# A change to a kernel

A Trainium2 kernel in Tile. Each change is traced through the code before it is run; then its result is given, and at the end why.

## The inputs

From the reference program:

~~~python
D_MODEL = 1024
BATCH = 1
SEQ = 4096
DEPTH = 1
CTX_LEN = 256
GRID_W = 64
D_HGRN = 512
HGRN_HEADS = 4
HGRN_HEAD_DIM = D_HGRN // HGRN_HEADS
HGRN_CHUNK = 64
D_CONV = 512
CONV_WIDTH = 31
D_MIX = D_HGRN + D_CONV
SPLITS = [D_HGRN, 2 * D_HGRN, 3 * D_HGRN, 4 * D_HGRN, 5 * D_HGRN,
          5 * D_HGRN + D_CONV, 5 * D_HGRN + 2 * D_CONV]
D_IN = 5 * D_HGRN + 3 * D_CONV
EPS = 1e-6
kernel_name = "hymba_hgrn2_conformer_dit_block"
_first_inputs = setup_inputs
_narrow_inputs = setup_inputs
_drawn_inputs = setup_inputs
def setup_inputs(seed: int = 0) -> dict:
    key = jax.random.key(seed)
    ks = jax.random.split(key, 20)
    nrm = jax.random.normal
    f32 = jnp.float32
    return {
        "x": nrm(ks[0], (BATCH, SEQ, D_MODEL), f32),
        "c": nrm(ks[1], (BATCH, D_MODEL), f32),
        "ctx": nrm(ks[2], (BATCH, CTX_LEN, D_MODEL), f32),
        "c_ctx": nrm(ks[3], (D_MODEL,), f32),
        "norm_g": 1.0 + 0.02 * nrm(ks[4], (DEPTH, D_MODEL), f32),
        "w_mod": 0.5 * D_MODEL ** -0.5 * nrm(ks[5], (DEPTH, D_MODEL, 3 * D_MODEL), f32),
        "b_mod": 0.02 * nrm(ks[6], (DEPTH, 3 * D_MODEL), f32),
        "w_in": D_MODEL ** -0.5 * nrm(ks[7], (DEPTH, D_MODEL, D_IN), f32),
        "lb_logits": 0.5 * nrm(ks[8], (DEPTH + 1, 2, D_HGRN), f32),
        "hgrn_norm_g": 1.0 + 0.02 * nrm(ks[9], (DEPTH, D_HGRN), f32),
        "conv_w": CONV_WIDTH ** -0.5 * nrm(ks[10], (DEPTH, CONV_WIDTH, D_CONV), f32),
        "conv_b": 0.02 * nrm(ks[11], (DEPTH, D_CONV), f32),
        "conv_ln_g": 1.0 + 0.02 * nrm(ks[12], (DEPTH, D_CONV), f32),
        "conv_ln_b": 0.02 * nrm(ks[13], (DEPTH, D_CONV), f32),
        "w_out": D_MIX ** -0.5 * nrm(ks[14], (DEPTH, D_MIX, D_MODEL), f32),
        "final_norm_g": 1.0 + 0.02 * nrm(ks[15], (D_MODEL,), f32),
    }
def setup_inputs(seed=0):
    import zlib
    import numpy as np
    out = dict(_first_inputs(seed))
    spreads = {}
    factors = {'ctx': 8.0,
     'c_ctx': 8.0,
     'norm_g': 8.0,
     'b_mod': 3.95,
     'hgrn_norm_g': 28.505,
     'conv_b': 24.531,
     'conv_ln_g': 40.192,
     'conv_ln_b': 39.072,
     'final_norm_g': 8.283}
    for name, (base, spread) in spreads.items():
        noise = np.random.default_rng([zlib.crc32(name.encode()), seed]).standard_normal(out[name].shape)
        drawn = base * np.exp(spread * noise) if base else spread * noise
        out[name] = __import__('jax').numpy.asarray(drawn.astype(out[name].dtype))
    for name, factor in factors.items():
        out[name] = (out[name] * factor).astype(out[name].dtype)
    return out
def setup_inputs(seed=0):
    out = dict(_narrow_inputs(seed))
    wider = {'hgrn_norm_g': 4.59, 'conv_ln_g': 4.67, 'conv_ln_b': 4.64, 'final_norm_g': 3.25}
    for name, times in wider.items():
        mean = out[name].mean()
        out[name] = (mean + times * (out[name] - mean)).astype(out[name].dtype)
    return out
def setup_inputs(seed=0):
    import zlib
    import numpy as np
    out = dict(_drawn_inputs(seed))
    spreads = {}
    factors = {}
    for name, (base, spread) in spreads.items():
        noise = np.random.default_rng([zlib.crc32(name.encode()), seed]).standard_normal(out[name].shape)
        drawn = base * np.exp(spread * noise) if base else spread * noise
        out[name] = __import__('jax').numpy.asarray(drawn.astype(out[name].dtype))
    for name, factor in factors.items():
        out[name] = (out[name] * factor).astype(out[name].dtype)
    return out
~~~

## The kernel

This version passes the check below. Parts that the changes do not touch are left out, as marked.

~~~python
from contextlib import ExitStack
import concourse.bass as bass
from concourse import mybir
from concourse._compat import with_exitstack
from concourse.masks import make_identity
F16 = mybir.dt.float16
BF16 = mybir.dt.bfloat16
F32 = mybir.dt.float32
F32R = mybir.dt.float32r
I32 = mybir.dt.int32
U8 = mybir.dt.uint8
AF = mybir.ActivationFunctionType
ALU = mybir.AluOpType
AX = mybir.AxisListType
PSUM = bass.MemoryType.PSUM
DRAM = bass.MemoryType.DRAM
P = 128
D = 1024
KC = D // P
T = 4096
TB = 256
NB = T // TB
CTX = 256
NH = 4
GW = 64
TAPS = 31
HALF = TAPS // 2
H = P // 2
EPS = 1e-6
# ... lines 30 to 33 left out
R_NG, R_BM, R_LB, R_HG, R_CB, R_LG, R_LBI = 0, 8, 32, 48, 52, 56, 60
NROW = 64
def merge(*gens):
    runs = []
    for n, g in gens:
        runs.append([0, n, g])
    while runs:
        r = min(runs, key=lambda r: r[0] / r[1])
        try:
            next(r[2])
            r[0] += 1
        except StopIteration:
            runs.remove(r)
def chain(*gs):
    for g in gs:
        yield from g
# ... lines 50 to 53 left out
def idle(n):
    for _ in range(n):
        yield
def rsqrt(nc, pool, out, v, n, tag, eng=None):
    eng = eng or nc.gpsimd
    y, t, h = out, pool.tile([P, n], F32, tag=tag + "t", name=tag + "t"), v
    nc.vector.tensor_scalar(y.bitcast(I32), v.bitcast(I32), -0.5, float(0x5F3759DF), ALU.mult, ALU.add)
    if n == 1:
        h = pool.tile([P, n], F32, tag=tag + "h", name=tag + "h")
        eng.tensor_scalar(h, v, -0.5, 0.0, ALU.mult, ALU.add)
    for _ in range(3):
        if n == 1:
            eng.tensor_scalar(t, y, y, h, ALU.mult, ALU.mult)
            eng.tensor_scalar(y, t, 1.5, y, ALU.add, ALU.mult)
        else:
            eng.tensor_tensor(t, y, y, ALU.mult)
            eng.tensor_tensor(t, t, v, ALU.mult)
            eng.tensor_scalar(t, t, -0.5, 1.5, ALU.mult, ALU.add)
            eng.tensor_tensor(y, y, t, ALU.mult)
# ... lines 73 to 78 left out
):
    nc = tc.nc
    x, cx, out = x[0], cx[0], out[0]
    w_mod, w_in, w_out, conv_w = w_mod[0], w_in[0], w_out[0], conv_w[0]
    cp = ctx.enter_context(tc.tile_pool(name="cp", bufs=1))
    sm = ctx.enter_context(tc.tile_pool(name="sm", bufs=2))
    dr = ctx.enter_context(tc.tile_pool(name="dr", bufs=1, space=DRAM))
    ps_pr = ctx.enter_context(tc.tile_pool(name="ps_pr", bufs=2, space=PSUM))
    ps_tr = ctx.enter_context(tc.tile_pool(name="ps_tr", bufs=2, space=PSUM))
    ps_lv = ctx.enter_context(tc.tile_pool(name="ps_lv", bufs=2, space=PSUM))
# ... lines 89 to 91 left out
    ident = const([P, P], name="ident")
    make_identity(nc, ident)
    ones = const([P, P], name="ones")
    nc.vector.memset(ones, 1.0)
    vec = const([P, NROW], name="vec")
# ... lines 97 to 99 left out
    lbv = const([P, 2, NH], name="lbv")
    oml = const([P, 2, NH], name="oml")
    gv = const([P, 2, KC], name="gv")
    shv = const([P, 2, KC], name="shv")
    ra = const([P, 2], name="ra")
    es = const([P, 2, 8], name="es")
    aTd = [dr.tile([P, 2, KC, TB], F16, tag=f"aTd{b}", name=f"aTd{b}") for b in range(NB)]
    opd = [dr.tile([P, NH * P], F32, tag=f"opd{g}", name=f"opd{g}") for g in range(T // P)]
    qbd = [dr.tile([P, NH * P], F32, tag=f"qbd{g}", name=f"qbd{g}") for g in range(T // P)]
    ubd = [dr.tile([P, NH * P], F32, tag=f"ubd{g}", name=f"ubd{g}") for g in range(T // P)]
# ... lines 110 to 115 stand in the diff
        e = sm.tile([P, 2], F32, tag="expo", name="expo")[:, 0 : ssq.shape[1]]
        nc.vector.tensor_scalar(e, ssq, 2.0 ** -80, None, ALU.max)
        ei = e.bitcast(I32)
        nc.vector.tensor_scalar(ei, ei, 24, 23, ALU.logical_shift_right, ALU.logical_shift_left)
        nc.vector.tensor_scalar(out_r, e, 2.0 ** 64, None, ALU.mult)
        nc.vector.reciprocal(out_s, out_r)
        nc.vector.tensor_scalar(out_s, out_s, 2.0 ** 14, None, ALU.mult)
    sc2 = const([P, KC, 2], name="sc2")
    rwall = const([P, 8, 2], name="rwall")
    def group_scale(ssq, g):
        with tc.high_priority():
            tot = sm.tile([P, 1], F32, tag="tot", name="tot")
            nc.vector.tensor_reduce(tot, ssq, AX.X, ALU.add)
            pb = ps_lv.tile([P, 512], F32, tag="lv", name="pb")
            nc.tensor.matmul(pb[:, 0:1], ones, tot, start=True, stop=True)
            rw = rwall[:, g, :]
            tot2 = sm.tile([P, 1], F32, tag="tot2", name="tot2")
# ... lines 133 to 137 left out
    def split_chunk(hi, lo, st, g, dve=False):
        rw = rwall[:, g, 0:1]
        if dve:
            nc.vector.tensor_scalar(hi, st, rw, None, ALU.mult)
        else:
            nc.scalar.activation(hi, st, AF.Copy, scale=rw)
        nc.vector.scalar_tensor_tensor(lo, st, rw, hi, ALU.mult, ALU.subtract)
    def win_rows(g, k, n):
        return w_in[k * P : (k + n) * P, 512 * g : 512 * g + 512].rearrange("(k p) n -> p k n", p=P)
    wp = ctx.enter_context(tc.tile_pool(name="wp", bufs=1))
    e1 = ctx.enter_context(tc.tile_pool(name="e1", bufs=1))
    with ExitStack() as s1:
        W = {g: wp.tile([P, 2, KC, 512], F16, tag=f"w{g}", name=f"w{g}") for g in (G_ZF, G_V, G_U, G_UG)}
        pair = wp.tile([P, 2, 2, KC, 512], F16, tag="pair", name="pair")
        W[G_ZB], W[G_Q] = pair[:, 0], pair[:, 1]
        m1 = s1.enter_context(tc.tile_pool(name="m1", bufs=1))
        marks = {"sig": []}
        def after(ins):
            return tc.issue_after(ins.ins)
# ... lines 157 to 167 stand in the diff
            nc.vector.tensor_scalar(ssq, ssq, 1.0 / D, EPS, ALU.mult, ALU.add)
            rsqrt(nc, sm, r, ssq, 2, "xr")
            for i in range(2):
                nc.vector.tensor_scalar(xt[i], xt[i], r[:, i : i + 1], None, ALU.mult)
            yield
            for hf in range(2):
                if spread and hf:
                    A = e1.tile([P, 4, TB], F32, tag="f", name="A2", bufs=2)
                else:
                    A = e1.tile([P, 4, TB], F32, tag="A", name="A")
                for k2 in range(2):
                    if spread and hf:
                        ps = ps_o.tile([P, 2, TB], F32, tag="o", name="ps_x")
                    else:
                        ps = ps_tr.tile([P, 2, TB], F32, tag="tr", name="ps_x")
                    for kk in range(2):
                        k = hf * 4 + k2 * 2 + kk
                        for i in range(2):
                            nc.tensor.transpose(ps[:, kk, i * P : (i + 1) * P], xt[i][:, k * P : (k + 1) * P], ident)
                    for kk in range(2):
                        k = hf * 4 + k2 * 2 + kk
                        nc.scalar.activation(A[:, k2 * 2 + kk, :], ps[:, kk, :], AF.Identity,
                                             scale=gv[:, which, k : k + 1], bias=shv[:, which, k : k + 1])
                    yield
                sl = slice(hf * 4, hf * 4 + 4)
                nc.vector.tensor_copy(aT[:, 0, sl, :], A)
# ... lines 194 to 199 stand in the diff
            for j in range(2):
                n = 0
                for wi, ai in PASSES:
                    for k in range(KC):
                        nc.tensor.matmul(ps[:, j, :], w[:, wi, k, (ct + j) * P : (ct + j + 1) * P], aT[:, ai, k, :],
# ... lines 205 to 208 left out
        def proj_v(which, aT, vt, i):
            pv = ps_pr.tile([P, 512], F32, tag="pr", name="pv")
            n = 0
            for wi, ai in PASSES:
                for k in range(KC):
                    nc.tensor.matmul(pv, aT[:, ai, k, i * P : (i + 1) * P], W[G_V][:, wi, k, :], start=n == 0, stop=n == 23)
# ... lines 215 to 217 left out
            nc.scalar.activation(vt, pv, AF.Copy, scale=es[:, which, G_V : G_V + 1])
            yield
        def proj_f(which, aT, fts):
            for d, g in ((0, G_ZF), (1, G_ZB)):
                for ct in (0, 2):
                    ps = ps_pr.tile([P, 2, TB], F32, tag="pr", name="ps_z")
                    yield from proj_cm(ps, W[g], aT, ct)
# ... lines 225 to 237 stand in the diff
        S = 512
        def raw(g):
            return W[g].rearrange("p a k n -> p (a k n)").bitcast(F32).rearrange("p (k n) -> p k n", n=512)
        def new_X():
# ... lines 242 to 248 stand in the diff
        def load_w(g, parts, k=0):
            for t in parts:
                n = t.shape[1]
                nc.sync.dma_start(t, win_rows(g, k, n))
                k += n
        def halves(t, n=4):
            return [t[:, i : i + n, :] for i in range(0, t.shape[1], n)]
        def scale_w(g, parts):
            ssq = sm.tile([P, 8], F32, tag="ssq", name="ssq")
            k = 0
            for i, t in enumerate(parts):
                n = t.shape[1]
                nc.scalar.activation(W[g].bitcast(BF16)[:, 0, k : k + n, :], t, AF.Square, accum_out=ssq[:, i : i + 1])
                k += n
            group_scale(ssq[:, 0 : len(parts)], g)
# ... lines 264 to 270 left out
        rows = m1.tile([NROW, P], F32, tag="sg", name="rows")
        cols = m1.tile([16, P], F32, tag="KT", name="cols")
        cwr = m1.tile([TAPS, 512], F32, tag="yr", name="cwr")
        for r0, src in ((R_C, c[0]), (R_CC, c_ctx)):
            nc.sync.dma_start(cols[r0 : r0 + 8, :], src.rearrange("(r p) -> r p", p=P))
        MOD = (2, 3, 0, 1)
        mod_st = {2: halves(raw(G_UG)), 3: halves(raw(G_U)), 0: halves(raw(G_Q)), 1: [new_X(), new_X()]}
        def load_mod(j, n):
            for i in range(0, KC, n):
# ... lines 280 to 282 left out
        for r0, src in ((R_NG, norm_g[0]), (R_BM, b_mod[0]), (R_LB, lb_logits.rearrange("a b n -> (a b n)")),
                        (R_HG, hgrn_norm_g[0]), (R_CB, conv_b[0]), (R_LG, conv_ln_g[0]), (R_LBI, conv_ln_b[0])):
# ... lines 285 to 296 left out
        pv1 = ps_lv.tile([P, 512], F32, tag="lv", name="pv1")
# ... lines 298 to 303 left out
        pv0 = ps_lv.tile([P, 512], F32, tag="lv", name="pv0")
# ... lines 305 to 310 left out
        pc0 = ps_lv.tile([P, 512], F32, tag="lv", name="pc0")
# ... lines 312 to 326 left out
                pt = ps_lv.tile([P, 512], F32, tag="lv", name="pt")
# ... lines 328 to 331 left out
        tmp8 = const([P, 2, KC], name="tmp8")
        tmps = const([P, 2, KC], name="tmps")
# ... lines 334 to 336 left out
        with tc.high_priority():
            for i in range(2):
                nc.vector.tensor_tensor(shv[:, i, :], mcol[:, 0:8, i], vec[:, R_BM : R_BM + 8], ALU.add)
                nc.vector.tensor_tensor(gv[:, i, :], mcol[:, 8:16, i], vec[:, R_BM + 8 : R_BM + 16], ALU.add)
                nc.vector.scalar_tensor_tensor(gv[:, i, :], gv[:, i, :], 1.0, vec[:, R_NG : R_NG + 8], ALU.add, ALU.mult)
            nc.vector.tensor_tensor(tmp8, gv, gv, ALU.mult)
            nc.vector.tensor_tensor(tmps, shv, shv, ALU.mult)
            nc.vector.scalar_tensor_tensor(tmp8, tmp8, 1024.0, tmps, ALU.mult, ALU.add)
            nc.vector.tensor_scalar(tmp8, tmp8, 2.0, None, ALU.mult)
            nc.vector.tensor_reduce(bnd, tmp8, AX.X, ALU.add)
            pb0 = ps_lv.tile([P, 512], F32, tag="lv", name="pb0")
# ... lines 348 to 350 left out
            for i in (1, 0):
                nc.vector.tensor_scalar(gv[:, i, :], gv[:, i, :], ta[:, i : i + 1], None, ALU.mult)
                nc.vector.tensor_scalar(shv[:, i, :], shv[:, i, :], ta[:, i : i + 1], None, ALU.mult)
        evac_scale(G_ZF)
        with tc.high_priority():
            for _ in prep_ctx:
                pass
        load_w(G_ZB, raws[G_ZB])
        scale_w(G_ZB, raws[G_ZB])
        evac_scale(G_ZB)
# ... lines 361 to 366 stand in the diff
        load_w(G_V, raws[G_V])
        it = e1.tile([P, H], I32, tag="q", name="it", bufs=2)
        ip = e1.tile([P, H], I32, tag="q", name="ip", bufs=2)
        nc.gpsimd.iota(it, pattern=[[1, H]], base=0, channel_multiplier=0)
        nc.gpsimd.iota(ip, pattern=[[0, H]], base=0, channel_multiplier=1)
        nc.vector.tensor_scalar(ip, ip, H - 1, None, ALU.bitwise_and)
        nc.vector.tensor_tensor(it, it, ip, ALU.bitwise_xor)
        for li, h in enumerate(LEVELS):
            nc.vector.tensor_scalar(ip, it, li, None, ALU.logical_shift_right)
            nc.vector.tensor_scalar(masks[:, li, :], ip, 1, None, ALU.is_equal)
        def later_weights():
            for g in (G_V, G_Q, G_UG, G_U):
                if g != G_V:
                    raws[g] = halves(new_X(), 2) + halves(new_X(), 2) if g == G_Q else small_tiles()
# ... lines 381 to 387 stand in the diff
                evac_scale(g)
                yield from split_w(g, raws[g])
        N_LW = 4 + 4 + 8 + 8
        def new_f(gi):
            return e1.tile([P, 2, NH, P], F32, tag="f", name="f", bufs=2)
        def new_v():
            return m1.tile([P, NH, P], F32, tag="v", name="v", bufs=2)
        def double_f(ft, FL, h):
# ... lines 396 to 399 left out
            else:
                a = fap(FL, flo(h), [[508, 2], [2, n]])
                b = fap(FL, flo(h) + 1, [[508, 2], [2, n]])
            nc.vector.tensor_tensor(fap(FL, flo(2 * h), [[508, 2], [1, n]]), a, b, ALU.mult)
        def flo(h):
            return {2: 0, 4: 256, 8: 384, 16: 448, 32: 480, 64: 496, 128: 504}[h]
        def half(ft, FL, h, b):
# ... lines 407 to 409 left out
            return fap(FL, flo(h) + b, [[508, 2], [2, n], [0, h]])
        def xhalf(X, h, b, i0, step, cnt):
            n = S // (2 * h)
            dims = [[step, cnt], [2 * h, n]] + ([[1, h]] if h > 1 else [])
            return fap(X, i0 * S + b * h, dims)
        def keys_to_u(X, vt, d):
            pk = ps_tr.tile([P, NH, P], F32, tag="tr", name="pk")
            for hd in range(NH):
                nc.tensor.transpose(pk[:, hd, :], X[:, 3 * d, hd * P : (hd + 1) * P], ident)
            KT = m1.tile([P, NH, P], F32, tag="KT", name="KT", bufs=1)
# ... lines 420 to 427 left out
        def new_FL():
            return m1.tile([P, 2, 508], F32, tag="FL", name="FL", bufs=2)
# ... lines 430 to 439 left out
        def context_states(fc, vc):
            Xs, FLs = [], []
            for gi in range(2):
                X = new_X()
                nc.vector.tensor_scalar(fap(X, 0, [[3 * S, 2], [1, S]]), fc[gi].rearrange("p d h t -> p d (h t)"), -1.0, 1.0, ALU.mult, ALU.add)
                Xs.append(X)
                FLs.append(new_FL())
            h = 1
            while h < P:
                for gi in range(2):
                    X, FL = Xs[gi], FLs[gi]
                    for d in range(2):
                        n = S // (2 * h)
                        xa = xhalf(X, h, d, 3 * d, S, 1)
                        if h == 1:
                            fa = fap(fc[gi], d * S + (1 - d), [[0, 1], [2, n]])
                        else:
                            fa = fap(FL, d * 508 + flo(h) + (1 - d), [[0, 1], [2, n], [0, h]])
                        nc.vector.tensor_tensor(xa, xa, fa, ALU.mult)
                    double_f(fc[gi], FL, h)
                yield
                h *= 2
            f0, f1 = FLs[0][:, :, 504:508], FLs[1][:, :, 504:508]
            nc.vector.tensor_copy(s_f, keys_to_u(Xs[0], vc[0], 0))
            yield
            nc.vector.tensor_copy(s_b, keys_to_u(Xs[1], vc[1], 1))
            yield
            update(s_f, f1[:, 0, :], keys_to_u(Xs[1], vc[1], 0))
            yield
            update(s_b, f0[:, 1, :], keys_to_u(Xs[0], vc[0], 1))
            yield
        N_CST = 11
        def project_fq(aT, d):
            d["f"] = [new_f(0), new_f(1)]
            yield from proj_f(0, aT, d["f"])
            d["q"] = [e1.tile([P, NH, P], F32, tag="q", name="q", bufs=2) for _ in range(2)]
            for ct in (0, 2):
                ps = ps_pr.tile([P, 2, TB], F32, tag="pr", name="ps_q")
                yield from proj_cm(ps, W[G_Q], aT, ct)
                for gi in range(2):
                    nc.scalar.activation(d["q"][gi][:, ct : ct + 2, :], ps[:, :, gi * P : (gi + 1) * P], AF.Copy, scale=es[:, 0, G_Q : G_Q + 1])
                yield
        N_FQ = 12
# ... lines 483 to 507 left out
        def row_conv(b, d):
# ... lines 509 to 515 left out
            for j in range(TAPS):
# ... lines 517 to 519 left out
                lo, hi = max(0, -dl), min(GW, GW - dl)
# ... lines 521 to 527 left out
        N_CONV = 2 * TAPS
        def hgrn(b, d):
            fts, Xs, FLs = d["f"], [new_X(), new_X()], [new_FL(), new_FL()]
            SD = m1.tile([P, 2, NH, H], F32, tag="SD", name="SD", bufs=1)
            def scores(keys, queries):
                pl = ps_lv.tile([P, 2, NH, H], F32, tag="lv", name="pl")
# ... lines 534 to 539 left out
            for gi in range(2):
                X, q = Xs[gi], d["q"][gi]
# ... lines 542 to 546 left out
                kap = m1.tile([P, NH, P], F32, tag="km", name="kap", bufs=3)
                nc.vector.tensor_tensor(kap.rearrange("p h t -> p (h t)"), X[:, 0, :], X[:, 3, :], ALU.add)
                kaps.append(kap)
                if gi == 1:
                    pl = scores(kaps, lambda gi, hd, t0: d["q"][gi][:, hd, t0 : t0 + H])
                    nc.scalar.copy(SD, pl)
                yield
            for li, h in enumerate(LEVELS):
                n = S // (2 * h)
                kms = []
                for gi in range(2):
                    km = m1.tile([P, NH, P], F32, tag="km", name="km", bufs=3)
                    kd = [[2 * h, n], [h, 2]] + ([[1, h]] if h > 1 else [])
                    ks = [[2 * h, n], [3 * S + h, 2]] + ([[1, h]] if h > 1 else [])
                    nc.scalar.copy(fap(km, 0, kd), fap(Xs[gi], 0, ks))
                    kms.append(km)
                qs = [[2 * h, H // (2 * h)], [S + h, 2]] + ([[1, h]] if h > 1 else [])
                pl = scores(kms, lambda gi, hd, t0: fap(Xs[gi], S + hd * P + t0, qs))
                for gi in range(2):
                    f, X, FL = fts[gi], Xs[gi], FLs[gi]
                    xa, xb = xhalf(X, h, 0, 0, S, 2), xhalf(X, h, 1, 2, S, 2)
                    nc.vector.tensor_tensor(xa, xa, half(f, FL, h, 1), ALU.mult)
                    nc.vector.tensor_tensor(xb, xb, half(f, FL, h, 0), ALU.mult)
                    double_f(f, FL, h)
                    if gi == 1:
                        nc.vector.copy_predicated(SD, fap(masks, li * H, [[0, 2 * NH], [1, H]]), pl)
                    yield
            h = H
            pl = ps_lv.tile([P, 2, NH, H], F32, tag="lv", name="pl")
            for gi in range(2):
                for hd in range(NH):
# ... lines 578 to 591 stand in the diff
                double_f(f, FL, h)
                nc.sync.dma_start(qbd[g], X[:, 1, :])
# ... lines 594 to 600 stand in the diff
                for hd in range(NH):
                    nc.tensor.matmul(po[:, hd, :], SC[:, hd, :], v[:, hd, :], start=True, stop=False)
                    nc.tensor.matmul(po[:, hd, :], X[:, 2, hd * P : (hd + 1) * P], s_f[:, hd, :], start=False, stop=True)
                update(s_f, FL[:, 0, 504:508], pu)
                osb = m1.tile([P, NH, P], F32, tag="ub", name="osb", bufs=2)
                nc.scalar.copy(osb, po)
                nc.sync.dma_start(opd[g], osb.rearrange("p h t -> p (h t)"))
                yield
                pu = keys_to_u(X, v, 1)
                ub = m1.tile([P, NH, P], F32, tag="ub", name="ub", bufs=2)
                nc.scalar.copy(ub, pu)
                nc.sync.dma_start(ubd[g], ub.rearrange("p h t -> p (h t)"))
                yield
        N_HGRN = 22
# ... lines 615 to 628 stand in the diff
                pg = ps_o.tile([P, 512], F32, tag="o", name="pg")
                nc.tensor.matmul(pg, ones, acc[:, sl], start=True, stop=True)
                nc.vector.tensor_tensor(bt[:, sl], bt[:, sl], pg, ALU.add)
            nc.sync.dma_start(gtd, bt)
            yield
# ... lines 634 to 674 stand in the diff
            side[7 + i] = [split_wo(2 * i), split_wo(2 * i + 1)]
        W2, late = {}, {}
        def load_w2():
            def gate_w(g, old):
                W2[g] = wp.tile([P, 2, KC, 512], F16, tag=f"w{old}", name=f"w2_{g}")
                for i in range(4):
                    nc.sync.dma_start(W2[g][:, :, 2 * i : 2 * i + 2, :].rearrange("p a k n -> p a (k n)"), w2d[g][i])
            def columns(b):
                nc.sync.dma_start(late["gu"][:, :, b * TB : (b + 1) * TB], gud[b])
# ... lines 684 to 693 left out
            for n, old in ((0, G_U), (1, G_V)):
                W2[0, n] = wp.tile([P, KC, 512], F32R, tag=f"w{old}", name=f"wo0{n}")
                nc.gpsimd.dma_start(W2[0, n], wod[0][n])
                yield
        N_W2 = 9
        blk = [{} for _ in range(NB)]
        aTs = {0: aT0}
        cur = {}
# ... lines 702 to 708 stand in the diff
                nc.sync.dma_start(aTd[b], aTs[b])
            else:
                late["gu"] = wp.tile([P, 2, T], F32, tag="pair", name="gu_all")
                late["yc"] = e1.tile([P, 2, 4, TB], F32, tag="aT", name="ycs", bufs=2)
            gens = [(N_HGRN, hgrn(b, d)), (N_CONV * 5 // 4, chain(idle(N_CONV // 4), row_conv(b, d)))]
            proj = [project_uv(b, aTs[b], d)]
            n_proj = N_UV
            if b + 1 < NB:
                proj.append(project_fq(aTs[b + 1], blk[b + 1]))
                n_proj += N_FQ
            else:
                n_proj *= 2
            gens.append((n_proj, chain(*proj)))
            if b in side:
# ... lines 723 to 729 stand in the diff
    with ExitStack() as s2:
# ... lines 731 to 737 stand in the diff
        def gates(b, d):
            aT = d["aT"]
            d["ga"] = e1.tile([P, 2, 512], F32, tag="f", name="ga", bufs=2)
            for i in (1, 0):
                ps = ps_pr.tile([P, 512], F32, tag="pr", name="ps_ga")
                n = 0
                for wi, ai in PASSES:
                    for k in range(KC):
                        nc.tensor.matmul(ps, aT[:, ai, k, i * P : (i + 1) * P], Wa[:, wi, k, :], start=n == 0, stop=n == 23)
# ... lines 747 to 749 left out
                nc.scalar.activation(d["ga"][:, i, :], ps, AF.Silu, scale=es[:, 0, G_GA : G_GA + 1])
            d["gb"] = []
            for ct in (0, 2):
                ps = ps_pr.tile([P, 2, TB], F32, tag="pr", name="ps_gb")
                for j in range(2):
                    n = 0
                    for wi, ai in PASSES:
                        for k in range(KC):
                            nc.tensor.matmul(ps[:, j, :], Wb[:, wi, k, (ct + j) * P : (ct + j + 1) * P], aT[:, ai, k, :],
# ... lines 759 to 762 left out
                if b % 2:
                    gb = e1.tile([P, 2, TB], F32, tag="q", name="gb", bufs=2)
                else:
                    gb = e1.tile([P, 2, TB], F32, tag=f"gu{2 - ct // 2}", name="gb")
                nc.scalar.activation(gb, ps, AF.Silu, scale=es[:, 0, G_GB : G_GB + 1])
                d["gb"].append(gb)
        N_GATE = 14
        def col_conv(b, d):
# ... lines 771 to 774 left out
            r0 = b * TB // GW
            nr = TB // GW
            for i in range(2):
                nc.vector.tensor_scalar(yc[:, 2 + i, :], gu_all[:, i, b * TB : (b + 1) * TB], convw[:, 2 + i, HALF : HALF + 1],
                                        vec[:, R_CB + 2 + i : R_CB + 3 + i], ALU.mult, ALU.add)
            yield
            for j in range(TAPS):
                dl = j - HALF
                lo, hi = max(r0, -dl), min(r0 + nr, GW - dl)
                if dl == 0:
                    continue
                for i in range(2):
                    if lo < hi:
                        ya = yc[:, 2 + i, (lo - r0) * GW : (hi - r0) * GW]
                        nc.vector.scalar_tensor_tensor(ya, gu_all[:, i, (lo + dl) * GW : (hi + dl) * GW], convw[:, 2 + i, j : j + 1],
                                                       ya, ALU.mult, ALU.add)
                    yield
        N_COL = 2 * TAPS - 1
        def load_group2(g, d):
            op = ops[:, g % 2]
            nc.sync.dma_start(op.rearrange("p h t -> p (h t)"), opd[g])
            qb = m2.tile([P, NH, P], F32, tag="qb", name="qb", bufs=1)
            nc.sync.dma_start(qb.rearrange("p h t -> p (h t)"), qbd[g])
            ub = m2.tile([P, NH, P], F32, tag="ub", name="ub", bufs=1)
            nc.sync.dma_start(ub.rearrange("p h t -> p (h t)"), ubd[g])
            d[g] = (op, ub, qb)
        def group_in(g, d):
            gi = g % 2
# ... lines 803 to 809 stand in the diff
                nc.tensor.matmul(pi[:, hd, :], qb[:, hd, :], s_b[:, hd, :], start=True, stop=True)
            nc.vector.tensor_tensor(op, pi, op, ALU.add)
            for hd in range(NH):
                nc.vector.scalar_tensor_tensor(s_b[:, hd, :], s_b[:, hd, :], fb_all[:, g, hd : hd + 1], ub[:, hd, :], ALU.mult, ALU.add)
            yield
            ps = ps_tr.tile([P, 512], F32, tag="tr", name="ps_c")
            for j in range(4):
                nc.tensor.transpose(ps[:, j * P : (j + 1) * P], yc[:, j, tk], ident)
            bs = sm.tile([P, 6], F32, tag="bs", name="bs")
            ba = sm.tile([P, 2], F32, tag="ba", name="ba")
            nc.vector.bn_stats(bs, ps)
            nc.vector.bn_aggr(ba, bs)
            nc.vector.tensor_scalar(ba[:, 1:2], ba[:, 1:2], EPS, None, ALU.add)
            r = sm.tile([P, 1], F32, tag="lnr", name="lnr")
            rsqrt(nc, sm, r, ba[:, 1:2], 1, "lnr")
            nm = sm.tile([P, 1], F32, tag="lnm", name="lnm")
            nc.gpsimd.tensor_tensor(nm, ba[:, 0:1], r, ALU.mult)
            nc.gpsimd.tensor_scalar(nm, nm, -1.0, 0.0, ALU.mult, ALU.add)
            yn = e1.tile([P, NH, P], F32, tag="gu0", name="yn")
# ... lines 829 to 835 stand in the diff
            ro = sm.tile([P, NH], F32, tag="or", name="or")
            rsqrt(nc, sm, ro, sq, NH, "or")
            yield
            ps = ps_tr.tile([P, NH, P], F32, tag="tr", name="ps_d")
            for j in range(4):
                nc.tensor.transpose(ps[:, j, :], yn[:, j, :], ident)
            for j in range(4):
                nc.scalar.activation(yn[:, j, :], ps[:, j, :], AF.Silu, scale=vec[:, R_LG + j : R_LG + j + 1],
                                     bias=vec[:, R_LBI + j : R_LBI + j + 1])
            yield
            for hd in range(NH):
                nc.scalar.activation(op[:, hd, :], op[:, hd, :], AF.Copy, scale=ro[:, hd : hd + 1])
            nc.vector.tensor_tensor(op, op, d["ga"][:, gi, :].rearrange("p (h t) -> p h t", t=P), ALU.mult)
# ... lines 849 to 851 left out
            yh = m2.tile([P, 2, NH, P], F32R, tag="yh", name="yh", bufs=2)
            yl = m2.tile([P, 2, NH, P], F32R, tag="yl", name="yl", bufs=2)
            nc.scalar.copy(yh[:, 1], yn)
            nc.vector.tensor_tensor(yl[:, 1], yn, yh[:, 1].bitcast(F32), ALU.subtract)
            yield
            ps = ps_tr.tile([P, NH, P], F32, tag="tr", name="ps_o")
            for hd in range(NH):
                nc.tensor.transpose(ps[:, hd, :], op[:, hd, :], ident)
            nc.scalar.copy(yh[:, 0], ps)
            nc.vector.tensor_tensor(yl[:, 0], ps, yh[:, 0].bitcast(F32), ALU.subtract)
            d["y", g] = (yh, yl, xt)
            yield
        N_IN = 7
        def group_out(g, d):
            yh, yl, h = d["y", g]
            hs = sm.tile([P, 2], F32, tag="hs", name="hs")
            for nh in range(2):
                sl = slice(nh * 512, nh * 512 + 512)
                py = ps_o.tile([P, 512], F32, tag="o", name="py")
                n = 0
                for y, wi in ((yh, 0), (yh, 1), (yl, 0)):
                    for k in range(KC):
                        nc.tensor.matmul(py, y[:, k // 4, k % 4, :], W2[wi, nh][:, k, :], start=n == 0, stop=n == 23)
                        n += 1
# ... lines 876 to 882 stand in the diff
            nc.vector.tensor_tensor(hv, hs[:, 0:1], hs[:, 1:2], ALU.add)
            nc.vector.tensor_scalar(hv, hv, 1.0 / D, EPS, ALU.mult, ALU.add)
            rsqrt(nc, sm, r, hv, 1, "hr")
            nc.vector.scalar_tensor_tensor(h, h, r, fng, ALU.mult, ALU.mult)
            nc.sync.dma_start(out[g * P : (g + 1) * P, :], h)
# ... lines 888 to 890 left out
        ds[NB - 1]["aT"] = aTs[NB - 1]
        merge((N_COL, col_conv(NB - 1, ds[NB - 1])), (N_GATE, gates(NB - 1, ds[NB - 1])))
        fng = e1.tile([P, D], F32, tag="A", name="fng")
        fg1 = final_norm_g.rearrange("(o n) -> o n", o=1)
        nc.sync.dma_start(fng, bass.AP(fg1.tensor, fg1.offset, [[0, P], [1, D]]))
        load_group2(NG - 1, ds[NB - 1])
        for n in range(2):
            W2[1, n] = m2.tile([P, KC, 512], F32R, tag=f"wo1{n}", name=f"wo1{n}")
            for k in range(0, KC, 4):
                nc.gpsimd.dma_start(W2[1, n][:, k : k + 4, :], wod[1][n][:, k : k + 4, :])
        pend = None
        for g in range(NG, -1, -1):
            gens = []
            if g < NG:
                gens.append((N_OUT, group_out(g, ds[g // 2])))
            if g > 0:
                if g > 1:
                    load_group2(g - 2, ds[(g - 2) // 2])
                gens.append((N_IN, group_in(g - 1, ds[(g - 1) // 2])))
# ... lines 910 to 922 left out
def kernel(**inputs):
# ... lines 924 to 930 left out
    for name in _INS:
        a = _np.ascontiguousarray(inputs[name])
        arrays[f"in_{name}_dram"] = a
        args.append(nc.dram_tensor(f"in_{name}_dram", a.shape, _mybir.dt.from_np(a.dtype), kind="ExternalInput").ap())
    for i, (shape, dtype) in enumerate(_OUTS):
        dt = _mybir.dt.from_np(_np.dtype(dtype))
        args.append(nc.dram_tensor(f"out_{i}_dram", shape, dt, kind="ExternalOutput").ap())
# ... lines 938 to 942 left out
~~~

## The check

Each version is built for the chip and then run in the instruction-level simulator with its race detector on. The run must end, and the outputs must be finite and agree with the reference within bounds. A version can fail by a data race, a semaphore race, a deadlock, NaN or inf, wrong values, a read of memory that it has not written, or a refusal by the build. The simulator fills memory that was never written with NaN and refuses most reads of bytes that still belong to an earlier tile. Tile gives a tile its slot at its first write; tiles of one tag take their slots in the order in which the code first writes them, while other ready work may be reordered; a deadlock over slots is found when the kernel is built. The race detector takes semaphore waits and drains, with what follows from them, as order. Queue order serves between TensorE's matmuls and transposes, except in the row-tile case below; on another engine it does not order a compute instruction's write after an earlier compute instruction's read, whatever the distance. It also counts as data races, when nothing orders them, two engines on one PSUM bank and 32-partition quadrant, reads included; two matmuls from different row tiles of one tiling mode into one bank and quadrant; and two Pool instructions in which different Q7 cores both read or both write the same 16 partitions, the cores being counted from each operand's start partition. A wait on an engine's compute instruction covers its earlier compute instructions. Most reads of SBUF or PSUM bytes last written under another tensor's name are refused, padding included.

## Change 1, to the kernel above

~~~diff
--- before.py
+++ after.py
@@ -110,6 +110,7 @@
     yrd = [dr.tile([P, 2, TB], F32, tag=f"yrd{b}", name=f"yrd{b}") for b in range(NB)]
     gud = [dr.tile([P, 2, TB], F32, tag=f"gud{b}", name=f"gud{b}") for b in range(NB)]
     gtd = dr.tile([P, D], F32, tag="gtd", name="gtd")
+    gsd = dr.tile([2, D], F32, tag="gsd", name="gsd")
     w2d = {g: [dr.tile([P, 2, 2 * 512], F16, tag=f"w2d{g}_{i}", name=f"w2d{g}_{i}") for i in range(4)] for g in (G_GA, G_GB)}
     wod = [[dr.tile([P, KC, 512], F32, tag=f"wod{i}_{n}", name=f"wod{i}_{n}") for n in range(2)] for i in range(2)]
     def exponent(out_s, out_r, ssq):
@@ -157,11 +158,11 @@
         def prep(src, r0, which, aT, spread=False):
             xt, ssq = [], sm.tile([P, 2], F32, tag="xssq", name="xssq")
             for i in range(2):
-                t = e1.tile([P, D], F32, tag="xt", name="xt", bufs=3)
+                t = e1.tile([P, D], F32, tag="xt", name="xt", bufs=2)
                 nc.sync.dma_start(t, src[r0 + i * P : r0 + (i + 1) * P, :])
                 xt.append(t)
             for i in range(2):
-                junk = e1.tile([P, D], BF16, tag="junk", name="junk")
+                junk = e1.tile([P, D], BF16, tag="A", name="junk")
                 nc.scalar.activation(junk, xt[i], AF.Square, accum_out=ssq[:, i : i + 1])
             yield
             r = sm.tile([P, 2], F32, tag="xr", name="xr")
@@ -194,6 +195,30 @@
                 marks["aT"] = nc.vector.tensor_tensor(aT[:, 1, sl, :], A, aT[:, 0, sl, :], ALU.subtract)
                 yield
         N_PREP = 8
+        def prep_rows(r0, aT):
+            for i in range(2):
+                t = e1.tile([P, D], F32, tag="xt", name="xt", bufs=2)
+                hl = e1.tile([P, 2, D], F16, tag="A", name="hl")
+                nc.sync.dma_start(t, x[r0 + i * P : r0 + (i + 1) * P, :])
+                yield
+                ssq = sm.tile([P, 1], F32, tag="xssq", name="xssq")
+                nc.scalar.activation(hl[:, 0, :].bitcast(BF16), t, AF.Square, accum_out=ssq)
+                nc.vector.tensor_scalar(ssq, ssq, 1.0 / D, EPS, ALU.mult, ALU.add)
+                r = sm.tile([P, 1], F32, tag="xr", name="xr")
+                rsqrt(nc, sm, r, ssq, 1, "xq")
+                yield
+                for sl in (slice(0, 512), slice(512, D)):
+                    ts = t[:, sl]
+                    nc.vector.scalar_tensor_tensor(ts, ts, r, gs[:, 0, sl], ALU.mult, ALU.mult)
+                    yield
+                    nc.vector.tensor_tensor(ts, ts, gs[:, 1, sl], ALU.add)
+                    nc.scalar.copy(hl[:, 0, sl], ts)
+                    yield
+                    nc.vector.tensor_tensor(hl[:, 1, sl], ts, hl[:, 0, sl], ALU.subtract)
+                    yield
+                for j in range(2):
+                    nc.sync.dma_start_transpose(aT[:, j, :, i * P : (i + 1) * P], hl[:, j, :])
+        N_ROWS = 16
         def new_aT():
             return e1.tile([P, 2, KC, TB], F16, tag="aT", name="aT", bufs=2)
         def proj_cm(ps, w, aT, ct):
@@ -225,13 +250,16 @@
                     for gi in range(2):
                         ins = nc.scalar.activation(fts[gi][:, d, ct : ct + 2, :], ps[:, :, gi * P : (gi + 1) * P],
                                                    AF.Sigmoid, scale=es[:, which, g : g + 1])
-                    if which:
-                        marks["sig"].append(ins)
+                    marks["sig"].append(ins)
                     for gi in range(2):
                         for j in range(2):
                             fa = fts[gi][:, d, ct + j, :]
-                            nc.vector.tensor_scalar(fa, fa, oml[:, d, ct + j : ct + j + 1], lbv[:, d, ct + j : ct + j + 1],
-                                                    ALU.mult, ALU.add)
+                            if gi:
+                                nc.scalar.activation(fa, fa, AF.Identity, scale=oml[:, d, ct + j : ct + j + 1],
+                                                     bias=lbv[:, d, ct + j : ct + j + 1])
+                            else:
+                                nc.vector.tensor_scalar(fa, fa, oml[:, d, ct + j : ct + j + 1], lbv[:, d, ct + j : ct + j + 1],
+                                                        ALU.mult, ALU.add)
                     yield
         masks = m1.tile([P, len(LEVELS), H], U8, name="masks")
         s_f = m1.tile([P, NH, P], F32, name="s_f")
@@ -242,7 +270,7 @@
             return m1.tile([P, 4, S], F32, tag="X", name="X", bufs=2)
         def small_tiles():
             res = []
-            for pool, tag, n, bufs in ((m1, "km", 3, 3), (e1, "gu0", 1, 1), (e1, "gu1", 1, 1), (e1, "gu2", 1, 1), (m1, "SC", 2, 2)):
+            for pool, tag, n, bufs in ((m1, "km", 3, 3), (e1, "gu0", 1, 1), (e1, "gu1", 1, 1), (e1, "gu2", 1, 1), (m1, "SC", 1, 1), (m1, "SD", 1, 1)):
                 for _ in range(n):
                     res.append(pool.tile([P, 1, 512], F32, tag=tag, name="raw", bufs=bufs))
             return res
@@ -361,6 +389,14 @@
         with after(marks["aT"]):
             for _ in split_w(G_ZB, raws[G_ZB]):
                 pass
+        gs = m1.tile([P, 2, D], F32, name="gs")
+        pgs = ps_lv.tile([P, 512], F32, tag="lv", name="pgs")
+        gsr = m1.tile([KC, 2, P], F32, tag="KT", name="gsr")
+        for i, t in enumerate((gv, shv)):
+            nc.tensor.transpose(pgs[0:KC, i * P : (i + 1) * P], t[:, 0, :], ident)
+        nc.vector.tensor_copy(gsr.rearrange("k a p -> k (a p)"), pgs[0:KC, 0 : 2 * P])
+        nc.sync.dma_start(gsd.rearrange("a (k p) -> k a p", p=P), gsr)
+        nc.sync.dma_start(gs, bass.AP(gsd.tensor, gsd.offset, [[0, P], [D, 2], [1, D]]))
         aT0 = new_aT()
         prep_x0 = prep(x, 0, 0, aT0)
         next(prep_x0)
@@ -381,7 +417,7 @@
                     load_w(g, raws[g])
                 i = {G_V: 0, G_Q: 1, G_UG: 2, G_U: 3}[g]
                 if i:
-                    with after(marks["sig"][i - 1]):
+                    with after(marks["sig"][-1]):
                         scale_w(g, raws[g])
                 else:
                     scale_w(g, raws[g])
@@ -578,14 +614,8 @@
                     lo, hi = slice(hd * P, hd * P + H), slice(hd * P + H, hd * P + P)
                     nc.tensor.matmul(pl[0:H, gi, hd, :], Xs[gi][:, 0, lo], Xs[gi][:, 2, hi], start=True, stop=True)
                     nc.tensor.matmul(pl[H:P, gi, hd, :], Xs[gi][:, 3, hi], Xs[gi][:, 1, lo], start=True, stop=True)
-            SCs = []
             for gi in range(2):
                 f, X, FL, g = fts[gi], Xs[gi], FLs[gi], 2 * b + gi
-                SC = m1.tile([P, NH, P], F32, tag="SC", name="SC", bufs=2)
-                for t0 in (0, H):
-                    nc.scalar.copy(SC[t0 : t0 + H, :, t0 : t0 + H], SD[t0 : t0 + H, gi])
-                    nc.scalar.copy(SC[t0 : t0 + H, :, H - t0 : P - t0], pl[t0 : t0 + H, gi])
-                SCs.append(SC)
                 xa, xb = xhalf(X, h, 0, 0, S, 2), xhalf(X, h, 1, 2, S, 2)
                 nc.vector.tensor_tensor(xa, xa, half(f, FL, h, 1), ALU.mult)
                 nc.vector.tensor_tensor(xb, xb, half(f, FL, h, 0), ALU.mult)
@@ -594,7 +624,11 @@
                 nc.vector.tensor_copy(fb_all[:, g, :], FL[:, 1, 504:508])
                 yield
             for gi in range(2):
-                X, FL, SC, v, g = Xs[gi], FLs[gi], SCs[gi], d["v"][gi], 2 * b + gi
+                X, FL, v, g = Xs[gi], FLs[gi], d["v"][gi], 2 * b + gi
+                SC = m1.tile([P, NH, P], F32, tag="SC", name="SC", bufs=1)
+                for t0 in (0, H):
+                    nc.scalar.copy(SC[t0 : t0 + H, :, t0 : t0 + H], SD[t0 : t0 + H, gi])
+                    nc.scalar.copy(SC[t0 : t0 + H, :, H - t0 : P - t0], pl[t0 : t0 + H, gi])
                 pu = keys_to_u(X, v, 0)
                 yield
                 po = ps_o.tile([P, NH, P], F32, tag="o", name="po")
@@ -615,14 +649,14 @@
         def gate_rows():
             acc = e1.tile([P, D], F32, tag="A", name="gacc")
             for k in range(KC):
-                t = e1.tile([P, D], F32, tag="xt", name="wmt", bufs=3)
+                t = e1.tile([P, D], F32, tag="xt", name="wmt", bufs=2)
                 nc.sync.dma_start(t, w_mod[k * P : (k + 1) * P, 2 * D : 3 * D])
                 if k == 0:
                     nc.vector.tensor_scalar(acc, t, sc2[:, k, 0:1], None, ALU.mult)
                 else:
                     nc.vector.scalar_tensor_tensor(acc, t, sc2[:, k, 0:1], acc, ALU.mult, ALU.add)
                 yield
-            bt = e1.tile([P, D], F32, tag="xt", name="bt", bufs=3)
+            bt = e1.tile([P, D], F32, tag="xt", name="bt", bufs=2)
             nc.sync.dma_start(bt, bass.AP(b_mod.tensor, b_mod.offset + 2 * D, [[0, P], [1, D]]))
             for j in range(2):
                 sl = slice(512 * j, 512 * j + 512)
@@ -634,41 +668,41 @@
         def scale_w2(g):
             ssq = sm.tile([P, 8], F32, tag="ssq", name="ssq")
             for i in range(4):
-                t = e1.tile([P, 2, 512], F32, tag="xt", name="wst", bufs=3)
+                t = e1.tile([P, 2, 512], F32, tag="xt", name="wst", bufs=2)
+                junk = e1.tile([P, 2, 512], BF16, tag="A", name="sqj")
                 nc.sync.dma_start(t, win_rows(g, 2 * i, 2))
                 yield
                 yield
-                junk = e1.tile([P, 2, 512], BF16, tag="junk", name="sqj")
                 nc.scalar.activation(junk, t, AF.Square, accum_out=ssq[:, i : i + 1])
                 yield
             group_scale(ssq[:, 0:4], g)
             evac_scale(g)
         def split_w2(g, i):
-            t = e1.tile([P, 2 * 512], F32, tag="xt", name="wst", bufs=3)
+            t = e1.tile([P, 2 * 512], F32, tag="xt", name="wst", bufs=2)
+            hl = e1.tile([P, 2, 2 * 512], F16, tag="A", name="hl")
             nc.sync.dma_start(t.rearrange("p (k n) -> p k n", n=512), win_rows(g, 2 * i, 2))
             yield
-            hl = e1.tile([P, 2, 2 * 512], F16, tag="A", name="hl")
             split_chunk(hl[:, 0, :], hl[:, 1, :], t, g)
             nc.sync.dma_start(w2d[g][i], hl)
             yield
         def split_wo(k):
-            gt = e1.tile([P, D], F32, tag="xt", name="gt", bufs=3)
-            nc.sync.dma_start(gt, gtd)
-            t = e1.tile([P, D], F32, tag="xt", name="wst", bufs=3)
-            nc.sync.dma_start(t, w_out[k * P : (k + 1) * P, :])
-            yield
-            if k < 4:
-                nc.vector.scalar_tensor_tensor(t, t, vec[:, R_HG + k : R_HG + k + 1], gt, ALU.mult, ALU.mult)
-            else:
-                nc.vector.tensor_tensor(t, t, gt, ALU.mult)
-            hi = e1.tile([P, D], F32R, tag="xt", name="hi", bufs=3)
-            lo = e1.tile([P, D], F32R, tag="A", name="lo")
-            nc.scalar.copy(hi, t)
-            nc.vector.tensor_tensor(lo, t, hi.bitcast(F32), ALU.subtract)
-            for i, y in ((0, hi), (1, lo)):
-                for n in range(2):
-                    nc.sync.dma_start(wod[i][n][:, k, :], y[:, 512 * n : 512 * n + 512].bitcast(F32))
-            yield
+            for n in range(2):
+                sl = slice(512 * n, 512 * n + 512)
+                gw = e1.tile([P, 2, 512], F32, tag="xt", name="gw", bufs=2)
+                hl = e1.tile([P, 2, 512], F32R, tag="A", name="hl")
+                nc.sync.dma_start(gw[:, 0, :], gtd[:, sl])
+                nc.sync.dma_start(gw[:, 1, :], w_out[k * P : (k + 1) * P, sl])
+                yield
+                w = gw[:, 1, :]
+                if k < 4:
+                    nc.vector.scalar_tensor_tensor(w, w, vec[:, R_HG + k : R_HG + k + 1], gw[:, 0, :], ALU.mult, ALU.mult)
+                else:
+                    nc.vector.tensor_tensor(w, w, gw[:, 0, :], ALU.mult)
+                nc.scalar.copy(hl[:, 0, :], w)
+                nc.vector.tensor_tensor(hl[:, 1, :], w, hl[:, 0, :].bitcast(F32), ALU.subtract)
+                for i in range(2):
+                    nc.sync.dma_start(wod[i][n][:, k, :], hl[:, i, :].bitcast(F32))
+                yield
         side = {1: [gate_rows()], 2: [scale_w2(G_GA), scale_w2(G_GB)]}
         for i in range(4):
             side[3 + i] = [split_w2(G_GA, i), split_w2(G_GB, i)]
@@ -702,7 +736,7 @@
         lw = later_weights()
         merge((N_CTX, context(cur)), (8, part(lw, 8)), (N_PREP, prep_x0))
         aTs[1] = new_aT()
-        merge((N_CST, context_states(*cur["c"])), (N_FQ, project_fq(aTs[0], blk[0])), (N_LW - 8, lw), (N_PREP, prep(x, TB, 0, aTs[1])))
+        merge((N_CST, context_states(*cur["c"])), (N_FQ, project_fq(aTs[0], blk[0])), (N_LW - 8, lw), (N_ROWS, prep_rows(TB, aTs[1])))
         for b in range(NB):
             d = blk[b]
             if b < NB - 1:
@@ -723,7 +757,7 @@
                 gens.append((26, chain(*side[b])))
             if b + 2 < NB:
                 aTs[b + 2] = new_aT()
-                gens.append((2 * N_PREP, chain(idle(N_PREP), prep(x, (b + 2) * TB, 0, aTs[b + 2]))))
+                gens.append((2 * N_ROWS, chain(idle(N_ROWS), prep_rows((b + 2) * TB, aTs[b + 2]))))
             if b == NB - 1:
                 gens.append((N_W2, load_w2()))
             merge(*gens)
@@ -731,7 +765,7 @@
         Wa, Wb = W2[G_GA], W2[G_GB]
         gu_all, ycs = late["gu"], late["yc"]
         m2 = s2.enter_context(tc.tile_pool(name="m2", bufs=1, reuse_waits="tile"))
-        ops = e1.tile([P, 2, NH, P], F32, tag="xt", name="ops", bufs=3)
+        ops = m2.tile([P, 2, NH, P], F32, name="ops")
         def load_block(b, d):
             d["aT"] = new_aT()
             nc.sync.dma_start(d["aT"], aTd[b])
@@ -803,7 +837,7 @@
             op, ub, qb = d[g]
             yc = d["yc"]
             tk = slice(gi * P, (gi + 1) * P)
-            xt = e1.tile([P, D], F32, tag="xt", name="xt", bufs=3)
+            xt = e1.tile([P, D], F32, tag="xt", name="xt", bufs=2)
             nc.sync.dma_start(xt, x[g * P : (g + 1) * P, :])
             pi = ps_lv.tile([P, NH, P], F32, tag="lv", name="pi")
             for hd in range(NH):
@@ -829,7 +863,7 @@
             nc.scalar.activation(yn.rearrange("p h t -> p (h t)"), ps, AF.Identity, scale=r, bias=nm)
             yield
             sq = sm.tile([P, NH], F32, tag="osq", name="osq")
-            junk = e1.tile([P, 512], BF16, tag="junk", name="jk")
+            junk = m2.tile([P, 512], BF16, tag="junk", name="jk")
             for hd in range(NH):
                 nc.scalar.activation(junk[:, 0:P], op[:, hd, :], AF.Square, accum_out=sq[:, hd : hd + 1])
             nc.vector.tensor_scalar(sq, sq, 1.0 / P, EPS, ALU.mult, ALU.add)
@@ -876,7 +910,7 @@
                         if n % 6 == 0:
                             yield
                 nc.vector.tensor_tensor(h[:, sl], py, h[:, sl], ALU.add)
-                junk = e1.tile([P, 512], BF16, tag="junk", name="jk")
+                junk = m2.tile([P, 512], BF16, tag="junk", name="jk")
                 nc.scalar.activation(junk, h[:, sl], AF.Square, accum_out=hs[:, nh : nh + 1])
             r = sm.tile([P, 1], F32, tag="hr", name="hr")
             hv = sm.tile([P, 1], F32, tag="hv", name="hv")
~~~

### Trace

1. Hunks in diff order.
 - `gsd`: new DRAM tile [2, 1024] F32.
 - `prep`: tag "xt" 3 to 2 slots; `junk` moves to tag "A".
 - `prep_rows`/`N_ROWS = 16`: tags "xt", "A", "xssq", "xr", new tags "xqt", "xqh"; DMA transposes into `aT`.
 - `proj_f`: every Sigmoid is marked; for gi=1 the affine step runs on ScalarE.
 - `small_tiles`: SC 2 becomes SC 1 plus SD 1.
 - `gs`, `pgs`, `gsr`: new m1 tile of 8 KiB, one "lv" bank, tag "KT".
 - `later_weights`: `marks["sig"][-1]`.
 - `hgrn`: SC is built in the last loop, with one slot.
 - `gate_rows`, `scale_w2`, `split_w2`, `split_wo`: two xt slots, scratch in "A".
 - Merges: `prep_rows` replaces `prep` for blocks 1 and up.
 - Phase 2: `ops` and `junk` move to m2, xt has two slots.

2. Space. In e1, xt loses 4096 bytes per partition and junk 2048, so -6144. In m1, `gs` adds 8192 and SC loses 2048, so +6144. In sm, xqt and xqh at 2 slots of 32 bytes add 128. Net phase 1 is +128 bytes. In phase 2, m2 gains 4096 (`ops`) and 1024 (`junk`) against e1's -6144. No tag "A" user exceeds 4096 bytes: `hl` F16 [2, 1024] is 4096, F32R [2, 512] is 4096. The full total cannot be formed from the printed lines; the growth is small.

3. Is `gs` the right vector in the right order? `t[:, 0, :]` is [128, 8]; its transpose goes to `pgs[0:8, i*128 : ...]`, columns 0 to 255. The copy reads exactly those. `gsr[k, a, p]` goes to `gsd` viewed as `a (k p) -> k a p`, so element d = 128k + p of row 0 is gv[p, 0, k]. The read `[[0, P], [D, 2], [1, D]]` repeats both rows on 128 partitions. The `ta` scaling of `gv` and `shv` stands earlier in the code, so the scaled values are taken. The tile is 2048 floats and the pattern reads 0 to 2047. The write and read of `gsd` meet in one Tile tensor, so the second DMA gets a semaphore wait. Closed.

4. `prep_rows` arithmetic. After Square with accumulation, `ssq` is scaled and `rsqrt` is called with n = 1: `h` = -v/2, t = y*y*h, y = (t + 1.5)*y, three times; a right Newton step. Then `ts*r*gs0`, plus `gs1`: the same as the old x*r, times gv, plus shv. Both old and new split into F16 high and F16 difference. The Square leaves BF16 junk in `hl[:, 0, :]`; does any of it reach the transpose? `nc.scalar.copy(hl[:, 0, sl], ts)` overwrites 0:512 and then 512:1024 before the subtract reads each. Both j halves are whole when the DMA is issued. Closed.

5. The transpose. `hl[:, j, :]` is [128 tokens, 1024]; the destination `aT[:, j, :, i*P : (i+1)*P]` is [128, 8, 128]. The wanted element is aT[p, j, k, t] = hl[t, j, 128k + p], the usual blocked reading of the transposed [1024, 128]. The dtype is 2-byte, the partition count is a multiple of 16, the destination is SBUF, and its start steps by 256 bytes, a multiple of 32. The DMA engines page of the Trainium skill allows the plain transpose only on SP or ACT and warns of two transposing streams in flight; all of these are issued from `nc.sync`, the only stream printed. How the builder maps the 3-D output is not stated; nothing printed contradicts the blocked reading.
 Four transposes (i = 0, 1; j = 0, 1) cover all 256 tokens and both halves.

6. Yields: per i there are 1 + 1 + 2*3 = 8, so 16, equal to `N_ROWS`. The last two transposes follow the last yield and run on the 17th `next`; `merge` runs each generator to StopIteration. The reader `project_fq(aTs[b + 1])` stands in a later merge than the writer. Closed.

7. Can "A" (one slot) and "xt" (two slots) lock? The danger is an "A" holder that needs further xt tiles. `acc` in `gate_rows` is one: it is held over 8 `wmt` tiles and `bt`. If `prep_rows` held both xt slots while its `hl` waited for `acc`, there would be a cycle. Block 1: `gate_rows` has 9 yields under weight 26, so its tail runs at 9/26 = 0.35. `prep_rows` stands behind `idle(16)` of 32, so its first DMA is at 0.5. `acc` is finished in the code before the first `t`. No cycle there.

8. Block 2: `scale_w2` makes 24 yields against weight 26 and overlaps `prep_rows`. Take t0, wst_a in xt and hl0 in A. The Square into `sqj` waits for hl0; hl0 needs only t0, `gs` and room in `aT`. The next xt tile takes whichever is freed. If `sqj` is written first, it needs only wst_a. No A holder asks for a new xt tile. Blocks 3 to 6 (`split_w2`) write `hl` after their xt tile, and blocks 7 to 10 (`split_wo`) write `hl` after `gw`; each side generator has one live xt tile, and `prep_rows` one. Closed.

9. Room in `aT`: two slots. aTs[b+2] waits for the readers of aTs[b], which in block b are `project_uv(b)` and the DMA to `aTd[b]`. The printed lines of neither use A or xt; the body of `project_uv` is left out. hl0 then holds A for longer, but only side work and the next `hl` of `prep_rows` wait for A. Closed as far as printed.

10. `prep` with two xt slots: `prep_ctx` is run out before `next(prep_x0)`, and both of its tiles fit. `junk` in A is written twice and released before `A` is first written. `prep_rows(TB)` starts in the merge after `prep_x0` ends. Whether the left-out `raws` lines use xt or A is not shown.

11. `marks["sig"][-1]`: G_Q's scale runs at the fifth step of 8 in the first merge, where the old code already indexed [0], so the list is non-empty. G_UG sees a context Sigmoid. G_U, at 8/16, sees a Sigmoid of block 0, which needs an "f" slot from `fc`. `fc` is last read at h = 1 in `context_states`, which needs the two X slots that `split_w(G_Q)` releases; none needs G_UG or G_U. The edge points backward and closes no cycle.

12. `proj_f` on ScalarE: `Identity` with [P,1] scale and bias gives f*oml + lbv. It is in place on one engine after Sigmoid; the read-after-write is tracked by Tile. Sigmoid and Identity need no special operand. Values are equal up to rounding.

13. `hgrn`: `pl` and `SD` now live into the second loop. "lv" has two banks; `pb` of `group_scale` can use the other. Writes to `SD` end in the level loop. SC for gi = 0 and 1: the four copies fill rows 0:64 and 64:128, both column halves, so no unwritten read. With one slot, gi = 1 waits for the gi = 0 matmuls, which depend on X, v, s_f and a `ps_o` bank, none of them on SC of gi = 1. `Xs` are scaled after the `pl` matmuls read them, and `pl` itself is unaffected. Does a third engine touch the bank of `pl`? While this last `pl` holds it, only TensorE writes it and then ScalarE reads it. Closed.

14. `small_tiles`: 3 + 1 + 1 + 1 + 1 + 1 = 8 tiles; SD is 2*4*64*4 = 2048 bytes, equal to [1, 512] F32. These are released by `split_w` before block 0's SD and SC.

15. `split_wo`: `gtd[:, sl]` and `w_out[..., sl]` fill both halves of `gw`; hi and lo go to `wod[0][n]` and `wod[1][n]`, column block n, as before. F32R is written by ScalarE copy and VectorE subtract, as engine-rounded values. Four yields per k, eight per block, under 26.

16. Phase 2: xt serves `group_out(g)` and `group_in(g-1)`, so two live tiles in two slots; `ops` no longer takes one. `ops` is loaded by `load_group2` before `group_in` reads it, under its own name. `junk` in m2 is ScalarE scratch, never read.

17. Weighing: the slot cycle of step 7 is avoided by a margin of 0.35 against 0.5, and the ordering edge of step 11 is backward. The riskiest new access is the transpose into `aT`, closed by `nc.sync.dma_start_transpose(aT[:, j, :, i * P : (i + 1) * P], hl[:, j, :])`, whose dtype, alignment and single stream fit the stated limits. What remains is 128 bytes of space growth and left-out lines. The forecast is that the version passes.

Verdict before the run: it passes the check (chance of passing: 76 in 100).

### Result

The version passed the check.

## Why change 1 passed

A near version deadlocked:

~~~text
DeadlockException: Deadlock detected!
Tile gu_all_16964 (needed by I-17508, InstDMACopy from kernel.py::715) is waiting for a slot of tag 'pair' of pool 'wp' (bufs=1); all of that tag's slots are held by pair_262.
Tile xt_4132 (needed by I-4133, InstDMACopy from kernel.py::202) is waiting for a slot of tag 'xt' (without tag= or offset=, a tile's tag is its name) of pool 'e1' (bufs=2); all of that tag's slots are held by wst_4093, xt_4130.
Tile km_4805 (needed by I-4806, InstTensorCopy from kernel.py::595) is waiting for a slot of tag 'km' (without tag= or offset=, a tile's tag is its name) of pool 'm1' (bufs=3); all of that tag's slots are held by kap_4694, kap_4756, km_4803.
[cut]
~~~

From that version to this one (the hunks that bear on the fault; 3 others are left out):

~~~diff
--- before.py
+++ after.py
@@ -197,28 +197,27 @@
         N_PREP = 8
         def prep_rows(r0, aT):
-            xt, ssq = [], sm.tile([P, 2], F32, tag="xssq", name="xssq")
             for i in range(2):
                 t = e1.tile([P, D], F32, tag="xt", name="xt", bufs=2)
+                hl = e1.tile([P, 2, D], F16, tag="A", name="hl")
                 nc.sync.dma_start(t, x[r0 + i * P : r0 + (i + 1) * P, :])
-                xt.append(t)
-            for i in range(2):
-                junk = e1.tile([P, D], BF16, tag="A", name="junk")
-                nc.scalar.activation(junk, xt[i], AF.Square, accum_out=ssq[:, i : i + 1])
-            yield
-            r = sm.tile([P, 2], F32, tag="xr", name="xr")
-            nc.vector.tensor_scalar(ssq, ssq, 1.0 / D, EPS, ALU.mult, ALU.add)
-            rsqrt(nc, sm, r, ssq, 2, "xr")
-            yield
-            for i in range(2):
-                nc.vector.scalar_tensor_tensor(xt[i], xt[i], r[:, i : i + 1], gs[:, 0, :], ALU.mult, ALU.mult)
-                nc.vector.tensor_tensor(xt[i], xt[i], gs[:, 1, :], ALU.add)
-                yield
-                hl = e1.tile([P, 2, D], F16, tag="A", name="hl")
-                nc.scalar.copy(hl[:, 0, :], xt[i])
-                nc.vector.tensor_tensor(hl[:, 1, :], xt[i], hl[:, 0, :], ALU.subtract)
+                yield
+                ssq = sm.tile([P, 1], F32, tag="xssq", name="xssq")
+                nc.scalar.activation(hl[:, 0, :].bitcast(BF16), t, AF.Square, accum_out=ssq)
+                nc.vector.tensor_scalar(ssq, ssq, 1.0 / D, EPS, ALU.mult, ALU.add)
+                r = sm.tile([P, 1], F32, tag="xr", name="xr")
+                rsqrt(nc, sm, r, ssq, 1, "xq")
+                yield
+                for sl in (slice(0, 512), slice(512, D)):
+                    ts = t[:, sl]
+                    nc.vector.scalar_tensor_tensor(ts, ts, r, gs[:, 0, sl], ALU.mult, ALU.mult)
+                    yield
+                    nc.vector.tensor_tensor(ts, ts, gs[:, 1, sl], ALU.add)
+                    nc.scalar.copy(hl[:, 0, sl], ts)
+                    yield
+                    nc.vector.tensor_tensor(hl[:, 1, sl], ts, hl[:, 0, sl], ALU.subtract)
+                    yield
                 for j in range(2):
                     nc.sync.dma_start_transpose(aT[:, j, :, i * P : (i + 1) * P], hl[:, j, :])
-                yield
-        N_ROWS = 6
+        N_ROWS = 16
         def new_aT():
             return e1.tile([P, 2, KC, TB], F16, tag="aT", name="aT", bufs=2)
@@ -668,8 +670,8 @@
             for i in range(4):
                 t = e1.tile([P, 2, 512], F32, tag="xt", name="wst", bufs=2)
+                junk = e1.tile([P, 2, 512], BF16, tag="A", name="sqj")
                 nc.sync.dma_start(t, win_rows(g, 2 * i, 2))
                 yield
                 yield
-                junk = e1.tile([P, 2, 512], BF16, tag="A", name="sqj")
                 nc.scalar.activation(junk, t, AF.Square, accum_out=ssq[:, i : i + 1])
                 yield
~~~

The easiest place to break is block 2, where `scale_w2` and the row preparation share two "xt" slots and one "A" slot.

The near version wrote both `xt[i]` tiles and both `junk` Squares before its first `yield`. By `merge`, side step 13 of 26 and preparation step 6 of 12 both stand at 0.5, and the side generator comes first. A `wst` is then live, with its `sqj` Square due only at 14/26. The preparation's second `xt` needs the slot of `wst`, and `wst` is freed by `sqj`. In code order of tag "A", `sqj` follows the second `junk`, which needs that second `xt`: a cycle. The message names the waiting `xt_4132` and the holders `wst_4093` and `xt_4130`; that this is block 2 is likely, from the step count. The waits of `km_4805` and `gu_all_16964` are likely consequences.

Now each pass of `for i in range(2):` takes one `t`. `hl` is first written at 17/32, ahead of `sqj` at 14/26, and needs only `t`, `ssq`, `gs` and `aT`. It finishes without another "xt", and then `sqj` runs. The deciding rule, one tag's first writes kept in code order and a slot given at first write, comes from the check's text. By it, moving the `tile()` call of `sqj` earlier changes nothing.

On a chip. No chip run of this version is shown, and a pass in the simulator leaves that open.

The trace in hindsight. The forecast was right. Step 8 decided it: "hl0 needs only t0, `gs` and room in `aT`". It did not place the steps: `hl` first comes at 17/32 and `sqj` at 14/26, so `hl` is first.

Step 1 is false in "every Sigmoid is marked": `marks["sig"].append(ins)` stands after the `gi` loop, so only the gi = 1 Sigmoid of each `ct` is marked, 4 of 8 per `proj_f` call.

Step 7 places the tail of `gate_rows` one step late: `merge` picks by steps already taken, so the ninth step, with `bt` and the last reads of `acc`, runs at 8/26 = 0.31, and 9/26 only ends the generator. Its conclusion stands.

The pass settles, for the simulator, step 5's guess at the transpose's 3-D output and the space total of step 2. Steps 9, 10, 11 and 14 rested partly on left-out bodies (`project_uv`, the `raws` lines, `context`, `double_f`, `split_w`); the build found no cycle there.

To carry over. When interleaved generators share small slot tags and a tag's bufs is cut, place each first write by its merge fraction, and check that whoever holds the single scratch slot, or comes before another in its order, can finish without a further slot that the other holds.
